# A change to a kernel

A Trainium2 kernel in raw Bass. Each change is traced through the code before it is run; then its result is given, and at the end why.

## The inputs

From the reference program:

~~~python
D_MODEL = 1024
BATCH = 1
SEQ = 512
DEPTH = 2
N_MIXERS = 2
N_POOL_LAYERS = (DEPTH + N_MIXERS - 1) // N_MIXERS
N_MLA_LAYERS = DEPTH // N_MIXERS
EXPAND = 2
POOL_WIDTH = EXPAND * D_MODEL
POOL_WINDOWS = (2, 4, 8, 16)
N_POOL_GROUPS = len(POOL_WINDOWS)
POOL_GROUP = POOL_WIDTH // N_POOL_GROUPS
N_HEADS = 16
QK_NOPE_DIM = 128
QK_ROPE_DIM = 64
QK_HEAD_DIM = QK_NOPE_DIM + QK_ROPE_DIM
V_HEAD_DIM = 128
Q_LORA_RANK = 384
KV_LORA_RANK = 256
MLA_WIDTH = N_HEADS * V_HEAD_DIM
MLA_IN_WIDTH = Q_LORA_RANK + KV_LORA_RANK + QK_ROPE_DIM + MLA_WIDTH
ROPE_THETA = 10000.0
Q_BLOCK = 128
EPS = 1e-6
DEPTH_2 = 1
ATT_PATTERNS = ((128, 1), (512, 4), (2048, 16))
ATT_GROUPS = len(ATT_PATTERNS)
ATT_HEADS = 8
ATT_HEAD_DIM = 64
ATT_WIDTH = ATT_HEADS * ATT_HEAD_DIM
ATT_BLOCK = 128
RWKV_WIDTH = D_MODEL
RWKV_HEAD_DIM = 64
RWKV_HEADS = RWKV_WIDTH // RWKV_HEAD_DIM
DECAY_LORA = 64
AAA_LORA = 64
GATE_LORA = 160
D_FF = 2816
CONV_WIDTH = 3
N_BRANCHES = 2
RMS_EPS = 1e-6
def setup_inputs(seed=0):
    out = dict(first_inputs(seed))
    for name, value in second_inputs(seed + 1).items():
        if name != "x":
            out[name + "_2"] = value
    return out
def setup_inputs(seed=0):
    import zlib
    import numpy as np
    out = dict(_drawn_inputs(seed))
    spreads = {}
    factors = {'pool_norm': 3.812,
     'pool_scale': 6.007,
     'mla_norm': 8.0,
     'mla_q_norm': 8.0,
     'mla_kv_norm': 8.0,
     'b_ada_2': 2.833,
     'norm1_w_2': 6.232,
     'b_gate_2': 8.0,
     'w2_2': 173.986,
     'a0_2': 8.0,
     'k_k_2': 200.0,
     'k_a_2': 8.0,
     'lnx_w_2': 200.0,
     'lnx_b_2': 200.0,
     'norm2_w_2': 29.568,
     'conv_b_2': 64.0,
     'w0_2': 7.651,
     'w_att_out_2': 2.76}
    for name, (base, spread) in spreads.items():
        noise = np.random.default_rng([zlib.crc32(name.encode()), seed]).standard_normal(out[name].shape)
        drawn = base * np.exp(spread * noise) if base else spread * noise
        out[name] = __import__('jax').numpy.asarray(drawn.astype(out[name].dtype))
    for name, factor in factors.items():
        out[name] = (out[name] * factor).astype(out[name].dtype)
    return out
~~~

## The kernel

This version passes the check below. Parts that the changes do not touch are left out, as marked.

~~~python
from contextlib import ExitStack, nullcontext
import numpy as np
import concourse.bass as bass
from concourse import mybir
P = 128
S = 512
D = 1024
DT = D // P
EPS = 1e-6
POOL_WINDOWS = (2, 4, 8, 16)
PAD = 16
HEADS = 16
# ... lines 13 to 18 left out
ATT_HEADS, ATT_DIM = 8, 64
# ... lines 20 to 28 left out
DOWN_K = (8, 8, 6)
# ... lines 30 to 40 left out
AX = mybir.AxisListType
ds = bass.ds
# ... lines 43 to 48 left out
for _name, _rows in VEC_ROWS:
# ... lines 50 to 55 left out
STRIP0 = {}
for _name, _n, _m in STREAM:
    STRIP0[_name] = sum(n * m for _, n, m in STREAM[:len(STRIP0)])
FILLS = {"pool": (12,) * 4, "pool_out": (2,) * 4, "lat": (2, 1, 2, 1), "mz": (4,) * 4, "heads": (16,) * 4,
         "mla_out": (2,) * 4, "att": (9,) * 4, "lora": (1, 0, 1, 1), "rkv": (8, 8, 8, 0), "mix": (8,) * 4,
         "wo": (2,) * 4, "up": (11,) * 4, "down": (2,) * 4}
FILL0 = {}
for _name, _n, _m in STREAM:
    FILL0[_name] = tuple(sum(FILLS[p][b] for p, _, _ in STREAM[:len(FILL0)]) for b in range(4))
ADA_W = 128
# ... lines 66 to 77 stand in the diff
        return (i * 2 + (before + 1)) * 16
    if j % 2 == 0 and STRIP0[ph] > STRIP0["rkv"]:
        before += PAIRS
    return (i * (m // 2) + before) * 16
# ... lines 82 to 123 left out
def build(nc, a, out):
    with ExitStack() as ctx:
# ... lines 126 to 128 left out
        def sem(name):
            if name not in sems:
                sems[name] = ctx.enter_context(nc.semaphore(name))
            return sems[name]
        bank = [ctx.enter_context(nc.psum_tensor(f"bank{b}", [P, S], F32)) for b in range(8)]
        scratch = nc.dram_tensor("stat_scratch", [4, S * ATT_HEADS], F32, kind="Internal").ap()
        raw = [sb(f"raw{b}", [P, 2048]) for b in range(2)]
        whi = [sb(f"whi{b}", [P, 2048], F32R) for b in range(2)]
        wlo = [sb(f"wlo{b}", [P, 2048], F32R) for b in range(2)]
        xT = sb("xT", [P, DT * S])
        hbuf = sb("hbuf", [P, 2 * DT * S], F32R)
        sq = sb("sq", [P, 2 * S])
        hf = sb("hf", [P, 2 * S])
        inv = sb("inv", [P, S])
        vec = sb("vec", [P, VEC_ALL])
        ident = sb("ident", [P, P])
        ones = sb("ones", [P, P])
# ... lines 146 to 156 left out
        ada, gain1, gain2 = cinv[:, 0:48], cinv[:, 48:56], cinv[:, 56:64]
        spare = sb("spare", [P, 1])
        eps_c = sb("eps_c", [P, 1])
# ... lines 160 to 163 left out
        def tile(buf, i):
            return buf[:, i * S:(i + 1) * S]
        def dtile(buf, i):
            return buf[:, ds(i * S, S)]
        def col(name, i):
            return vec[:, VEC0[name] + i:VEC0[name] + i + 1]
# ... lines 170 to 209 left out
        with ExitStack() as st:
# ... lines 211 to 225 left out
            with ExitStack() as st2:
                yr = sb("yr", [P, PAIRS * S], F32, st2)
                with ExitStack() as st3:
# ... lines 229 to 262 left out
                    IW = [tile(sq, h) for h in range(2)]
                    IU = [tile(hf, h) for h in range(2)]
# ... lines 265 to 279 left out
        V, A, G, M = nc.vector, nc.scalar, nc.gpsimd, nc.tensor
        products_done, raw_split = sem("products_done"), sem("raw_split")
        raw_loaded = [sem(f"raw_loaded{b}") for b in range(2)]
        evac = [sem(f"bank_taken{b}") for b in range(4)]
# ... lines 284 to 287 left out
        def out_tile_taken(ph, t):
            b = (t // 2 % 2) * 2 + t % 2
            return evac[b], fill(ph, b) + t // 4 + 1
# ... lines 291 to 367 left out
                    sp.wait_ge(sem("norm.lo"), NORM0["n_kv"]["lo"] + 2)
# ... lines 369 to 403 left out
        def _(pool):
# ... lines 405 to 443 left out
            for ph, n, m in STREAM:
                with phase_loop(pool, n) as i:
                    for j in range(m):
                        s = STRIP0[ph] + i * m + j
                        par = j % 2
                        _, K, W = strip_source(ph, i, j)
                        pool.wait_ge(raw_loaded[par], loaded_value(ph, i, j, m))
                        pool.wait_ge(products_done, done_value(s, 1) - 4)
# ... lines 452 to 454 left out
                        if ph == "heads" and j == 0:
# ... lines 456 to 463 left out
                            for r_, h_, l_ in parts:
                                last = G.tensor_tensor(l_, r_, f32(h_), ALU.subtract)
                            last.then_inc(raw_split, 1)
# ... lines 467 to 469 left out
                        G.tensor_tensor(l, r, f32(h), ALU.subtract).then_inc(raw_split, 1)
                    if ph == "heads":
                        for q in range(ADA_N):
                            if q == 0:
                                pool.wait_ge(sem("ada.col"), i + 1)
                            pool.wait_ge(sem("ada.c"), i * ADA_N + q + 1)
                            take_wait()
                            buf = adaw[q % 3]
                            for half in (4 * ADA_W, 2 * ADA_W, ADA_W):
                                pool.drain()
                                to = buf[:, 0:half] if half > ADA_W else adaacc[:, q * ADA_W:(q + 1) * ADA_W]
# ... lines 481 to 535 stand in the diff
        lat_out = [(tile(latH, d), tile(latL, d)) for d in range(5)]
# ... lines 537 to 549 stand in the diff
                    if half_at is not None and k + 1 == half_at:
                        mm.then_inc(products_done, 1)
                return mm
            def strip_ready(s):
                pe.wait_ge(raw_split, split_value(s))
            def bank_free(ph, b, n):
                if isinstance(n, int) and fill(ph, b) + n == 0:
                    return
# ... lines 558 to 568 stand in the diff
                    for nn in range(2):
                        for half in range(2):
                            strip_ready(STRIP0[ph] + i * 4 + nn * 2 + half)
                            for j in range(2):
                                b = nn * 2 + j
                                if half == 0:
                                    bank_free(ph, b, i)
                                product(bank[b][:, :], half, 256, j * P, P, acts[half * 8:half * 8 + 8],
                                        first=(half == 0), last=(half == 1)).then_inc(products_done, 1)
            pe.wait_ge(sem("consts"), 1)
            pe.wait_ge(sem("x_loaded"), 16)
            for d in range(DT):
                if d >= 2:
                    pe.wait_ge(sem("xt.taken"), d - 1)
# ... lines 583 to 585 left out
                mm.then_inc(sem("xt.t"), 1)
# ... lines 587 to 592 left out
            for g in range(4):
                s0 = STRIP0["pool"] + g * 6
                for j in range(4):
                    two_tiles("pool", s0 + j, j % 2, 3 * g + j // 2, h_out,
                              ready=(sem("norm.lo"), NORM0["n_pool"]["lo"] + 1) if g == 0 and j == 0 else None)
                for j in range(2):
                    two_tiles("pool", s0 + 4 + j, j, 3 * g + 2, pool_acts,
                              ready=(sem("pool.lo"), 4 * g + 1) if j == 0 else None)
            out_product("pool_out", [(tile(y1H, k), tile(y1L, k)) for k in range(16)], sem("pool.ylo"))
            pe_norm(pe, "n_mla", DT)
            for j in range(4):
                s, par, w = STRIP0["lat"] + j, j % 2, LAT[j][1]
                ready = (sem("norm.lo"), NORM0["n_mla"]["lo"] + 1) if j == 0 else None
# ... lines 606 to 618 left out
            pe.wait_ge(sem("norm.lo"), NORM0["n_q"]["lo"] + 3)
            pe.wait_ge(sem("norm.lo"), NORM0["n_kv"]["lo"] + 2)
# ... lines 621 to 623 left out
            with pe.Fori(0, 8) as i:
# ... lines 625 to 659 left out
                def scores(u):
# ... lines 661 to 664 left out
                    dst = score_bank[u % 3]
# ... lines 666 to 700 left out
                pe.wait_ge(sem("ada.acc"), i * ADA_N + (ADA_N + 3))
                bank_free("heads", 3, i * 2 + 1)
                for t in range(6):
                    mm = M.matmul(bank[3][:, t:t + 1], adaacc[:, t * P:(t + 1) * P], ones[:, 0:1],
                                  start=True, stop=True)
# ... lines 706 to 713 stand in the diff
                for kind in range(2):
                    for j in range(2):
                        two_tiles("att", sg + kind * 2 + j, j, 3 * g + kind, h_out,
                                  ready=(sem("norm.lo"), NORM0["n_1"]["lo"] + 1) if g == 0 and kind == 0 and j == 0 else None)
                for j in range(2):
                    strip_ready(sg + 4 + j)
                    for hv in range(2):
                        b = j * 2 + hv
                        bank_free("att", b, 3 * g + 2)
                        for t in range(2):
                            blk = hv * 2 + t
                            dst = bank[b][:, t * 256:(t + 1) * 256]
                            for k in range(DT):
# ... lines 727 to 730 left out
                                wh, wl = whi[j][:, k * 256:(k + 1) * 256], wlo[j][:, k * 256:(k + 1) * 256]
# ... lines 732 to 734 left out
                        mm.then_inc(products_done, 1)
# ... lines 736 to 739 left out
                def scores(u):
                    h, blocks = units[u]
                    U = units_before + u
                    if U >= 2:
                        pe.wait_ge(sem("att.exp"), U - 1)
                    dst, rows = bank[4 + U % 2], slice((h % 2) * 64, (h % 2) * 64 + 64)
                    for qb, kb0, nk, c0 in att_rows(blocks):
                        w = nk * P
                        mask = neg_dil[:, :] if g == 2 else neg_band[:, (2 - nk) * P:2 * P]
                        base = (h // 2) * S
# ... lines 750 to 753 left out
                def turned(u):
                    U = units_before + u
# ... lines 756 to 762 left out
                def values(u):
                    h, blocks = units[u]
                    U = units_before + u
# ... lines 766 to 863 left out
                tiles = {"D": IN4, "N4": IN4, "Z": IN4, "DA": IA4, "A4": IA4, "N2": IA8, "A8": IA8,
                         "A2": IE, "E": IE, "U": IU, "W": IW}
# ... lines 866 to 910 left out
            def solution(p, c):
# ... lines 912 to 916 left out
                mm.then_inc(sem("sq.sa"), 1)
            def state_result(p, par, c):
                cs = slice(c * P, (c + 1) * P)
                pe.wait_ge(sem("sq.se"), p * 4 + c + 1)
                if c < 3:
                    M.matmul(bank[6][:, 0:64], bN[par][:, cs], sapad[:, 0:64], start=True, stop=True,
                             skip_group_check=True)
                    M.matmul(bank[6][:, 64:P], bN[par][:, cs], sapad[:, 192:256], start=False, stop=True,
                             skip_group_check=True)
                    for h in range(2):
                        mm = M.matmul(bank[6][:, h * 64:h * 64 + 64], kN[par][:, cs],
                                      vpad[par][:, c * 256 + h * 192:c * 256 + h * 192 + 64],
                                      start=False, stop=True, skip_group_check=True)
                    if c > 0:
                        mm = M.matmul(bank[6][:, 0:P], ident[:, :], state[:, :], start=False, stop=True,
                                      skip_group_check=True)
                    mm.then_inc(sem("sq.s"), 1)
                for h in range(2):
                    mm = M.matmul(bank[7][:, cs], sapad[:, h * P:(h + 1) * P], Gqb[h][:, cs], start=False,
                                  stop=True, skip_group_check=True)
                if c == 3:
                    mm.then_inc(sem("sq.y"), 1)
            def gate(p):
# ... lines 940 to 949 left out
                M.matmul(bank[5][:, :], same[64][:, :], kN[par][:, :], start=True, stop=True).then_inc(sem("gn.v"), 1)
            def pair(p, par, follows, more):
                grams(p, par, follows)
# ... lines 953 to 961 stand in the diff
                solution(p, 1)
                state_result(p, par, 1)
                right_side(p, par, 2)
# ... lines 965 to 967 left out
                state_result(p, par, 2)
# ... lines 969 to 996 left out
            with pe.Fori(0, 4) as i:
# ... lines 998 to 1000 left out
                pe.wait_ge(sem("mx.lo"), 12)
# ... lines 1002 to 1006 left out
                    two_tiles("wo", STRIP0["wo"] + i * 2 + j, j, i, mix_acts)
            pe_norm(pe, "n_2", DT)
            with pe.Fori(0, 11) as i:
                for j in range(2):
                    two_tiles("up", STRIP0["up"] + i * 2 + j, j, i, h_out,
                              ready=(sem("norm.lo"), NORM0["n_2"]["lo"] + 1) if j == 0 else None)
            pe.wait_ge(sem("up.lo"), FT)
            with pe.Fori(0, 2) as i:
                for nn in range(2):
                    for kk_ in range(3):
                        j6 = nn * 3 + kk_
                        k0 = sum(DOWN_K[:kk_])
                        acts = [(tile(fH, k), tile(fL, k)) for k in range(k0, k0 + DOWN_K[kk_])]
                        strip_ready(STRIP0["down"] + i * 6 + j6)
                        for j in range(2):
                            b = nn * 2 + j
                            if kk_ == 0:
                                bank_free("down", b, i)
# ... lines 1025 to 1036 stand in the diff
        @block.scalar
        def _(act):
            act.wait_ge(sem("vecrow_zero"), 1)
            for row, n, w, src in vec_dmas:
                c0 = row // P * P
                act.dma_start(vecrow[row % P:row % P + n, c0:c0 + w], src).then_inc(sem("vec_loaded"), 16)
            for d in range(DT):
                act.wait_ge(sem("xt.t"), d + 1)
                A.copy(xt[d], bank[5 + d % 2][:, :]).then_inc(sem("xt.taken"), 1)
            def product_ready(s, half):
                act.wait_ge(products_done, done_value(s, half))
            act.drain()
            act_norm(act, "n_pool", xt, D, lambda e, d: e.wait_ge(sem("xt.taken"), d + 1), h_out)
            for g in range(4):
                s0 = STRIP0["pool"] + 6 * g
                for t in range(4):
# ... lines 1053 to 1056 left out
                    A.copy(upad[n % 2][:, PAD:PAD + S], bank[t][:, :]).then_inc(evac[t], 1)
# ... lines 1058 to 1062 left out
            act_norm(act, "n_mla", xt, D, lambda e, d: e.wait_ge(*out_tile_taken("pool_out", d)), h_out)
            act.wait_ge(sem("norm.lo"), NORM0["n_mla"]["lo"] + DT)
# ... lines 1065 to 1067 left out
            for t, (s, half, b) in enumerate(((0, 0, 0), (0, 1, 1), (1, 0, 2), (1, 1, 3), (2, 1, 0))):
                product_ready(s0 + s, half)
                A.copy(lat_t[t], bank[b][:, :]).then_inc(evac[b], 1)
            act.wait_ge(sem("trig.r"), 1)
            A.activation(sinT[:, :], tile(ang, 0), ACT.Sin).then_inc(sem("trig.s"), 1)
            A.activation(tile(ang, 1), tile(ang, 0), ACT.Sin, scale=0.5).then_inc(sem("trig.s"), 1)
# ... lines 1074 to 1083 left out
            act.wait_ge(sem("norm.lo"), NORM0["n_kv"]["lo"] + 2)
            act.wait_ge(sem("krope"), 1)
            score_bank, turn_bank = (bank[4], bank[5], bank[0]), (bank[6], bank[1])
            with act.Fori(0, 8) as i:
                sq_ = STRIP0["heads"] + i * 2
                product_ready(sq_, 0)
                for h in range(2):
                    A.copy(tile(qT, h), bank[h][:, :]).then_inc(evac[h], 1)
                product_ready(sq_ + 1, 0)
                for h, b in ((0, 3), (1, 0)):
                    A.activation(tile(kT, h), bank[b][:, :], ACT.Copy, scale=QK_SCALE).then_inc(evac[b], 1)
                product_ready(sq_ + 1, 1)
                for b in (1, 2):
                    A.copy(vN[:, (b - 1) * 512:b * 512], bank[b][:, :]).then_inc(evac[b], 1)
# ... lines 1098 to 1110 left out
                def upper_part(h):
                    act.wait_ge(sem("m.y"), i * 2 + h + 1)
                    A.copy(dtile(y2H, i * 2 + h), dtile(zm, i * 2 + h)).then_inc(sem("m.hi"), 1)
# ... lines 1114 to 1117 left out
                        exponentials(u + 2)
                    take_turned(u)
                    if u == 6:
                        upper_part(0)
# ... lines 1122 to 1129 stand in the diff
                sg = STRIP0["att"] + g * 6
                for kind, dst in ((0, aq), (1, ak)):
                    for t in range(4):
                        product_ready(sg + kind * 2 + t // 2, t % 2)
                        o, x = tile(dst, t), bank[t][:, :]
                        if g:
                            o, x = o.rearrange("p (b q) -> p b q", b=4), x.rearrange("p (q b) -> p b q", b=4)
                        A.activation(o, x, ACT.Copy, scale=ATT_DIM ** -0.5 if kind == 0 else 1.0)\
# ... lines 1138 to 1141 left out
                for j in range(2):
                    for hv in range(2):
# ... lines 1144 to 1146 left out
                        for par in range(2):
                            cp = A.copy(av6[:, 2 * hv:2 * hv + 2, 2 * j:2 * j + 2, par, par, :], x[:, :, :, par, :])
                        cp.then_inc(evac[b], 1)
                units = att_units(g)
                def take_pair(u):
                    h = units[u][0]
                    act.wait_ge(sem("att.pv"), units_before + u + 1)
                    A.copy(tile(num[g], h // 2), bank[7][:, :]).then_inc(sem("att.num"), 1)
                def pair_ends(u):
                    return units[u][0] % 2 == 1 and (u + 1 == len(units) or units[u + 1][0] != units[u][0])
                for u in range(len(units) + 2):
                    if u < len(units):
                        h, blocks = units[u]
                        U = units_before + u
# ... lines 1161 to 1263 left out
            def pair(p, par, more):
# ... lines 1265 to 1289 left out
                act.wait_ge(sem("sq.y"), p + 1)
                A.activation(aT[par][:, :], bank[7][:, :], ACT.Copy, scale=SCAN_SCALE ** -2).then_inc(sem("gn.y"), 1)
# ... lines 1292 to 1294 left out
                A.activation(kN[par][:, :], rT[par][:, :], ACT.Square).then_inc(sem("gn.q"), 1)
# ... lines 1296 to 1314 left out
            act.wait_ge(sem("norm.lo"), NORM0["n_1"]["lo"] + DT)
            for k in range(12):
                src, dst = (tile(at, k), tile(atH, k)) if k < 4 else (tile(yr, k - 4), tile(rH, k - 4))
                A.copy(dst, src).then_inc(sem("mx.hi"), 1)
            with act.Fori(0, 4) as i:
                s0 = STRIP0["mix"] + i * 4
                for j, buf in enumerate((sq, hf)):
                    for half in range(2):
                        act.wait_ge(sem("mx.lo2"), i * 2 + 1)
# ... lines 1324 to 1330 stand in the diff
                s0 = STRIP0["up"] + i * 2
                for t in range(4):
                    act.wait_ge(sem("up.conv"), i * 4 + t + 1)
                    product_ready(s0 + t // 2, t % 2)
                    A.copy(cpad[t % 2][:, 2:2 + S], bank[t][:, :]).then_inc(evac[t], 1)
# ... lines 1336 to 1342 stand in the diff
                if t >= 2:
                    act.wait_ge(sem(f"out_stored{t % 2}"), 16)
                A.copy(yout[t % 2][:, half * S:(half + 1) * S], bank[4 + q % 2][:, :]).then_inc(sem("fin.out"), 1)
        @block.vector
        def _(dve):
            def product_ready(s, half):
                dve.wait_ge(products_done, done_value(s, half))
            def split(hi, lo, x):
                V.tensor_copy(hi, x)
# ... lines 1352 to 1372 left out
            V.tensor_scalar(neg_dil[:, :], tmp_mask[:, :], BIG, -BIG, ALU.mult, ALU.add).then_inc(sem("masks"), 1)
            dve.wait_ge(sem("vec.t"), 1)
            V.tensor_copy(vec[:, :], bank[4][:, 0:VEC_ALL]).then_inc(sem("vec.ready"), 1)
# ... lines 1376 to 1383 left out
            for g, w in enumerate(POOL_WINDOWS):
                s0 = STRIP0["pool"] + 6 * g
                for t in range(4):
# ... lines 1387 to 1401 left out
                    if g >= 1 and t == 0:
                        product_ready(s0 - 1, 1)
                    split(tile(poolH, t), tile(poolL, t), mean).then_inc(sem("pool.lo"), 1)
                    dve.drain()
                for t in range(4):
                    product_ready(s0 + 4 + t // 2, t % 2)
                    dve.wait_ge(evac[t], 3 * g + 2)
                    y = tmp[t % 2][:, 0:S]
                    V.scalar_tensor_tensor(y, bank[t][:, :], col("pool_scale", 4 * g + t), tile(zp, t),
                                           ALU.mult, ALU.mult).then_inc(evac[t], 1)
# ... lines 1412 to 1427 stand in the diff
            dve.drain()
            V.tensor_scalar(a0_, a0_, invf[:, 0:1], None, ALU.mult)
            dve.drain()
            V.tensor_scalar(a1_, a0_, 1.0 / (2.0 * np.pi), ROUND, ALU.mult, ALU.add)
            dve.drain()
            V.tensor_scalar(a1_, a1_, ROUND, None, ALU.subtract)
            for part in TWO_PI:
                dve.drain()
                V.scalar_tensor_tensor(a0_, a1_, -part, a0_, ALU.mult, ALU.add)
# ... lines 1437 to 1445 left out
            def rotate(x, t, turned, rows):
                V.tensor_tensor(t, x[0:rows, :], cosT[0:rows, :], ALU.mult)
                for q in range(0, rows, 32):
                    o = q ^ 32
                    last = V.tensor_tensor(turned[q:q + 32, :], x[o:o + 32, :], sinT[q:q + 32, :], ALU.mult)
# ... lines 1451 to 1464 left out
            with dve.Fori(0, 8) as i:
# ... lines 1466 to 1474 left out
                rotate(bank[2], tile(sq, 0), tile(sq, 1), P).then_inc(evac[2], 1)
                dve.drain()
                V.tensor_tensor(qrope[:, :], tile(sq, 0), tile(sq, 1), ALU.add).then_inc(sem("qrope"), 1)
# ... lines 1478 to 1493 left out
                def lower_part(h):
                    dve.wait_ge(sem("m.hi"), i * 2 + h + 1)
                    V.tensor_tensor(dtile(y2L, i * 2 + h), dtile(zm, i * 2 + h), f32(dtile(y2H, i * 2 + h)),
                                    ALU.subtract).then_inc(sem("m.lo"), 1)
# ... lines 1498 to 1506 left out
                        gated(0)
                lower_part(0)
                gated(1)
# ... lines 1510 to 1516 stand in the diff
            for gain, name, c0 in ((gain1, "norm1_w_2", DT), (gain2, "norm2_w_2", 4 * DT)):
# ... lines 1518 to 1527 stand in the diff
            for g in range(3):
                units = att_units(g)
                def maxima(u):
                    h, blocks = units[u]
                    U = units_before + u
# ... lines 1533 to 1535 left out
                    for run in runs:
                        qb, _, nk, c0 = run[0]
# ... lines 1538 to 1540 left out
                        last = V.tensor_reduce(nmax[:, m0:m0 + (n - 1) * ATT_HEADS + 1:ATT_HEADS], x, AX.X, ALU.max,
                                               negate=True)
                    last.then_inc(sem("att.max"), 1)
                def take_turned(u):
                    U = units_before + u
# ... lines 1546 to 1564 left out
            for g in range(3):
                last = V.tensor_tensor(facs[g], zden[:, :], negs[g], ALU.subtract)
# ... lines 1567 to 1577 left out
            for g in range(3):
                last = V.tensor_tensor(facs[g], facs[g], zden[:, :], ALU.mult)
# ... lines 1580 to 1682 left out
            def pair(p, par, follows, more):
# ... lines 1684 to 1702 left out
                for k, step in enumerate(INVERSE):
                    for h in range(2):
                        waited = False
                        for which, (_, _, by, to, part) in enumerate(step["mm"]):
# ... lines 1707 to 1713 left out
                            if to == "A2":
                                last = V.tensor_copy(IE[h][:, :], x)
                            else:
                                dst = columns(IU[h] if to == "+U" else IW[h], part)
                                last = V.tensor_tensor(dst, x, dst, ALU.add)
# ... lines 1719 to 1743 left out
            for k in range(12):
                src, hi, lo = (tile(at, k), tile(atH, k), tile(atL, k)) if k < 4 else \
                    (tile(yr, k - 4), tile(rH, k - 4), tile(rL, k - 4))
                dve.wait_ge(sem("mx.hi"), k + 1)
                V.tensor_tensor(lo, src, f32(hi), ALU.subtract).then_inc(sem("mx.lo"), 1)
            dve.drain()
            with dve.Fori(0, 4) as i:
                s0 = STRIP0["mix"] + i * 4
                for half in range(2):
                    dve.wait_ge(evac[half], fill("mix", half) + i * 2 + 1)
                    product_ready(s0 + 2, half)
                    V.tensor_tensor(tile(sq, half), bank[half][:, :], tile(sq, half), ALU.mult).then_inc(evac[half], 1)
                for half in range(2):
                    b = 2 + half
                    dve.wait_ge(evac[b], fill("mix", b) + i * 2 + 1)
                    product_ready(s0 + 3, half)
                    V.tensor_tensor(tile(hf, half), bank[b][:, :], tile(hf, half), ALU.mult).then_inc(evac[b], 1)
                    dve.drain()
                    V.tensor_tensor(tile(sq, half), tile(sq, half), tile(hf, half), ALU.add)
# ... lines 1763 to 1778 stand in the diff
            dve.drain()
            cw, cb = VEC0["conv_w_2"], VEC0["conv_b_2"]
            with dve.Fori(0, 11) as i:
                for t in range(4):
                    n = i * 2 + (FT if t >= 2 else 0) + t % 2
                    u, acc = cpad[t % 2], tile(sq if t < 2 else hf, t % 2)
                    wt = [vec[:, ds(n + (cw + 2 * FT * j), 1)] for j in range(3)]
# ... lines 1786 to 1790 left out
                    V.scalar_tensor_tensor(acc, u[:, 2:S + 2], wt[2], acc, ALU.mult, ALU.add)\
                        .then_inc(sem("up.conv"), 1)
                    if t >= 2:
                        j = t - 2
                        dve.drain()
                        dve.wait_ge(sem("up.silu"), i * 2 + j + 1)
                        V.tensor_tensor(acc, acc, tile(sq, j), ALU.mult)
# ... lines 1798 to 1812 stand in the diff
        "r_k_2", "lnx_w_2", "lnx_b_2", "w_att_out_2", "w_rwkv_out_2", "w_o_2", "norm2_w_2", "w_up_2", "conv_w_2",
        "conv_b_2", "w_down_2", "norm_f_w_2"]
def kernel(**inputs):
# ... lines 1816 to 1829 left out
~~~

## The check

Each version is built for the chip and then run in the instruction-level simulator with its race detector on. The run must end, and the outputs must be finite and agree with the reference within bounds. A version can fail by a data race, a semaphore race, a deadlock, NaN or inf, wrong values, a read of memory that it has not written, or a refusal by the build. The simulator fills memory that was never written with NaN and refuses most reads of bytes that still belong to an earlier tile.

## Change 1, to the kernel above

~~~diff
--- before.py
+++ after.py
@@ -66,12 +66,11 @@
 ADA_N = 6 * D // 8 // ADA_W
 RAW_CREDIT = 2
 SPLIT_CREDIT = 4
-NORMS = [("n_pool", DT, True), ("n_mla", DT, True), ("n_q", 3, True), ("n_kv", 2, True), ("n_fin", DT, False),
-         ("n_1", DT, True), ("n_2", DT, True), ("n_out", DT, False)]
-NORM0 = {}
-for _k, (_name, _, _) in enumerate(NORMS):
-    _all, _split = sum(n for _, n, _ in NORMS[:_k]), sum(n for _, n, o in NORMS[:_k] if o)
-    NORM0[_name] = {"sq": _all, "sum": _all, "hf": _all, "rms": _k, "hi": _split, "lo": _split}
+NORM_COUNTS = ("sq", "sum", "rms", "hf", "lo")
+NORMS = [("n_pool", DT, 1, 1, DT, DT), ("n_mla", DT, 1, 1, DT, DT), ("n_q", 3, 1, 1, 3, 3), ("n_kv", 2, 1, 1, 2, 2),
+         ("n_fin", 2 * DT, 2, 1, 0, 0), ("n_1", 0, 0, 1, DT, DT), ("n_2", DT, 1, 1, DT, DT), ("n_out", DT, 1, 1, DT, 0)]
+NORM0 = {row[0]: {c: sum(r[1 + n] for r in NORMS[:k]) for n, c in enumerate(NORM_COUNTS)}
+         for k, row in enumerate(NORMS)}
 def loaded_value(ph, i, j, m):
     before = STRIP0[ph] // 2 + j // 2 + 1
     if ph == "rkv" and j == 0:
@@ -481,55 +480,70 @@
                                 add = G.tensor_tensor(to, buf[:, 0:half], buf[:, half:2 * half], ALU.add)
                             add.then_inc(sem("ada.acc"), 1)
                             pool.drain()
-        def act_norm(act, name, srcs, width, src_ready, outs):
-            n = len(srcs)
-            for d in range(n):
+        def act_squares(act, name, srcs, src_ready, gains=None):
+            each = 2 if gains else 1
+            for d, x in enumerate(srcs):
                 src_ready(act, d)
-                if d >= 2:
-                    act.wait_ge(sem("norm.sum"), NORM0[name]["sum"] + d - 1)
-                A.activation(tile(sq, d % 2), srcs[d], ACT.Square).then_inc(sem("norm.sq"), 1)
-            act.wait_ge(sem("norm.sum"), NORM0[name]["sum"] + n)
-            A.activation(inv[:, :], bank[7][:, :], ACT.Sqrt, scale=1.0 / width, bias=eps_c[:, 0:1])\
-                .then_inc(sem("norm.rms"), 1)
-            if outs:
-                for d in range(n):
-                    act.wait_ge(sem("norm.hf"), NORM0[name]["hf"] + d + 1)
-                    A.copy(outs[d][0], tile(hf, d % 2)).then_inc(sem("norm.hi"), 1)
+                base = NORM0[name]["sq"] + each * d
+                for n in range(each):
+                    b = n if gains else d % 2
+                    if d >= (1 if gains else 2):
+                        act.wait_ge(sem("norm.acc"), base + n - 1)
+                    A.activation(tile(sq, b), x, ACT.Square, scale=gains[d] if n else 1.0)\
+                        .then_inc(sem("norm.sq"), 1)
+        def act_rms(act, name, width, out_, src):
+            if name != "n_1":
+                act.wait_ge(sem("norm.sum"), NORM0[name]["sum"] + 1)
+            A.activation(out_, src, ACT.Sqrt, scale=1.0 / width, bias=eps_c[:, 0:1]).then_inc(sem("norm.rms"), 1)
+        def act_upper(act, name, outs, shifts=None):
+            for d, (hi, _) in enumerate(outs):
+                act.wait_ge(sem("norm.hf"), NORM0[name]["hf"] + d + 1)
+                if shifts is None:
+                    cp = A.copy(hi, tile(hf, d % 2))
+                else:
+                    cp = A.activation(hi, tile(hf, d % 2), ACT.Identity, bias=shifts[d])
+                cp.then_inc(sem("norm.hi"), 1)
+        def act_norm(act, name, srcs, width, src_ready, outs, shifts=None):
+            act_squares(act, name, srcs, src_ready)
+            act_rms(act, name, width, inv[:, :], bank[7][:, :])
+            act_upper(act, name, outs, shifts)
         def pe_norm(pe, name, n):
-            for d in range(n):
-                pe.wait_ge(sem("norm.sq"), NORM0[name]["sq"] + d + 1)
-                M.matmul(bank[7][:, :], ones[:, :], tile(sq, d % 2), start=(d == 0), stop=(d == n - 1))\
-                    .then_inc(sem("norm.sum"), 1)
-        def dve_norm(dve, name, srcs, gains, outs, shifts=None):
-            n = len(srcs)
+            pe.wait_ge(sem("norm.acc"), NORM0[name]["sq"] + n)
+            M.matmul(bank[7][:, :], ones[:, :], inv[:, :], start=True, stop=True).then_inc(sem("norm.sum"), 1)
+        def add_squares(dve, name, d, which=None):
+            dve.wait_ge(sem("norm.sq"), NORM0[name]["sq"] + (d if which is None else 2 * d + which) + 1)
+            acc, x = (tile(hf, 0) if which else inv[:, :]), tile(sq, d % 2 if which is None else which)
+            dve.drain()
+            add = V.tensor_tensor(acc, acc, x, ALU.add) if d else V.tensor_copy(acc, x)
+            add.then_inc(sem("norm.acc"), 1)
+        def dve_inverse(dve, name):
             dve.wait_ge(sem("norm.rms"), NORM0[name]["rms"] + 1)
             V.reciprocal(inv[:, :], inv[:, :])
             dve.drain()
-            if not outs:
-                for d in range(n):
-                    V.scalar_tensor_tensor(srcs[d], srcs[d], gains[d], inv[:, :], ALU.mult, ALU.mult)\
-                        .then_inc(sem("norm.hf"), 1)
-                return
+        def dve_split(dve, name, srcs, gains, outs, shifts=None):
+            n = len(srcs)
             def normed(d):
                 if d >= 2:
-                    dve.wait_ge(sem("norm.hi"), NORM0[name]["hi"] + d - 1)
-                if shifts is None:
-                    V.scalar_tensor_tensor(tile(hf, d % 2), srcs[d], gains[d], inv[:, :], ALU.mult, ALU.mult)\
-                        .then_inc(sem("norm.hf"), 1)
-                else:
-                    V.scalar_tensor_tensor(tile(hf, d % 2), srcs[d], gains[d], inv[:, :], ALU.mult, ALU.mult)
-                    dve.drain()
-                    V.tensor_scalar(tile(hf, d % 2), tile(hf, d % 2), shifts[d], None, ALU.add)\
-                        .then_inc(sem("norm.hf"), 1)
+                    dve.wait_ge(sem("norm.hi"), NORM0[name]["lo"] + d - 1)
+                V.scalar_tensor_tensor(tile(hf, d % 2), srcs[d], gains[d], inv[:, :], ALU.mult, ALU.mult)\
+                    .then_inc(sem("norm.hf"), 1)
             normed(0)
             for d in range(n):
                 if d + 1 < n:
                     normed(d + 1)
                 dve.drain()
-                dve.wait_ge(sem("norm.hi"), NORM0[name]["hi"] + d + 1)
-                V.tensor_tensor(outs[d][1], tile(hf, d % 2), f32(outs[d][0]), ALU.subtract)\
-                    .then_inc(sem("norm.lo"), 1)
-                dve.drain()
+                dve.wait_ge(sem("norm.hi"), NORM0[name]["lo"] + d + 1)
+                x, (hi, lo) = tile(hf, d % 2), outs[d]
+                low = V.tensor_tensor(lo, x, f32(hi), ALU.subtract) if shifts is None else \
+                    V.scalar_tensor_tensor(lo, x, shifts[d], f32(hi), ALU.add, ALU.subtract)
+                low.then_inc(sem("norm.lo"), 1)
+                dve.drain()
+        def dve_norm(dve, name, srcs, gains, outs, shifts=None, added=False):
+            if not added:
+                for d in range(len(srcs)):
+                    add_squares(dve, name, d)
+            dve_inverse(dve, name)
+            dve_split(dve, name, srcs, gains, outs, shifts)
         xt = [tile(xT, d) for d in range(DT)]
         h_out = [(hH[d], hL[d]) for d in range(DT)]
         lat_t = [tile(lat, d) for d in range(5)]
@@ -537,13 +551,11 @@
         cols = lambda name, n: [col(name, d) for d in range(n)]
         @block.tensor
         def _(pe):
-            def product(dst, slot, W, c0, cw, acts, first=True, last=True, ready=None, half_at=None):
+            def product(dst, slot, W, c0, cw, acts, first=True, last=True, half_at=None):
                 n = len(acts)
                 for k in range(n):
                     wh = whi[slot][:, k * W + c0:k * W + c0 + cw]
                     wl = wlo[slot][:, k * W + c0:k * W + c0 + cw]
-                    if ready is not None:
-                        pe.wait_ge(ready[0], ready[1] + k)
                     M.matmul(dst, wh, acts[k][0], start=(first and k == 0), stop=False)
                     M.matmul(dst, wh, acts[k][1], start=False, stop=False)
                     mm = M.matmul(dst, wl, acts[k][0], start=False, stop=(last and k == n - 1))
@@ -558,11 +570,24 @@
                 pe.wait_ge(evac[b], fill(ph, b) + n)
             def two_tiles(ph, s, par, n, acts, ready=None):
                 strip_ready(s)
+                if ready is not None:
+                    for j in range(2):
+                        bank_free(ph, par * 2 + j, n)
+                    for k in range(len(acts)):
+                        pe.wait_ge(ready[0], ready[1] + k)
+                        for j in range(2):
+                            dst, c0 = bank[par * 2 + j][:, :], k * 256 + j * P
+                            wh, wl = whi[par][:, c0:c0 + P], wlo[par][:, c0:c0 + P]
+                            M.matmul(dst, wh, acts[k][0], start=(k == 0), stop=False)
+                            M.matmul(dst, wh, acts[k][1], start=False, stop=False)
+                            mm = M.matmul(dst, wl, acts[k][0], start=False, stop=(k == len(acts) - 1))
+                            if k == len(acts) - 1:
+                                mm.then_inc(products_done, 1)
+                    return
                 for j in range(2):
                     b = par * 2 + j
                     bank_free(ph, b, n)
-                    product(bank[b][:, :], par, 256, j * P, P, acts, ready=ready if j == 0 else None)\
-                        .then_inc(products_done, 1)
+                    product(bank[b][:, :], par, 256, j * P, P, acts).then_inc(products_done, 1)
             def out_product(ph, acts, ready):
                 pe.wait_ge(ready, 16)
                 with pe.Fori(0, 2) as i:
@@ -706,8 +731,8 @@
                 mm.then_inc(sem("ada.col"), 1)
                 values(1)
             out_product("mla_out", [(y2H[:, k * S:(k + 1) * S], tile(y2L, k)) for k in range(16)], sem("m.lo"))
-            pe_norm(pe, "n_fin", DT)
-            pe_norm(pe, "n_1", DT)
+            pe_norm(pe, "n_fin", 2 * DT)
+            M.matmul(bank[6][:, :], ones[:, :], tile(hf, 0), start=True, stop=True).then_inc(sem("norm.sum"), 1)
             units_before = 0
             for g in range(3):
                 sg = STRIP0["att"] + g * 6
@@ -953,9 +978,9 @@
                 inverse(p, more)
                 right_side(p, par, 0)
                 solution(p, 0)
+                state_result(p, par, 0)
                 if more:
                     lora_products(p + 1)
-                state_result(p, par, 0)
                 right_side(p, par, 1)
                 if more:
                     key_norms(p + 1)
@@ -1025,12 +1050,13 @@
                             product(bank[b][:, :], j6 % 2, 256, j * P, P, acts, first=(kk_ == 0),
                                     last=(kk_ == 2)).then_inc(products_done, 1)
             pe_norm(pe, "n_out", DT)
-            pe.wait_ge(sem("norm.hf"), NORM0["n_out"]["hf"] + DT)
             for q in range(8):
                 t, half = q // 2, q % 2
                 if q >= 2:
                     pe.wait_ge(sem("fin.out"), q - 1)
                 for d in range(4):
+                    if q < 2:
+                        pe.wait_ge(sem("norm.hf"), NORM0["n_out"]["hf"] + half * 4 + d + 1)
                     mm = M.transpose(bank[4 + q % 2][:, d * P:(d + 1) * P],
                                      xT[:, (half * 4 + d) * S + t * P:(half * 4 + d) * S + (t + 1) * P], ident[:, :])
                 mm.then_inc(sem("fin.t"), 1)
@@ -1122,8 +1148,12 @@
                 act.wait_ge(sem("ada.col"), i + 2)
                 A.copy(ada[:, ds(i * 6, 6)], bank[3][:, 0:6]).then_inc(evac[3], 1)
                 upper_part(1)
-            act_norm(act, "n_fin", xt, D, lambda e, d: e.wait_ge(*out_tile_taken("mla_out", d)), None)
-            act_norm(act, "n_1", xt, D, lambda e, d: e.wait_ge(sem("norm.hf"), NORM0["n_fin"]["hf"] + d + 1), h_out)
+            act_squares(act, "n_fin", xt, lambda e, d: e.wait_ge(*out_tile_taken("mla_out", d)),
+                        cols("final_norm", DT))
+            act_rms(act, "n_fin", D, inv[:, :], bank[7][:, :])
+            act.wait_ge(sem("fin.ms"), 1)
+            act_rms(act, "n_1", D, tile(hf, 0), tile(hf, 1))
+            act_upper(act, "n_1", h_out, [ada[:, d:d + 1] for d in range(DT)])
             act.wait_ge(sem("norm.lo"), NORM0["n_1"]["lo"] + DT)
             units_before = 0
             for g in range(3):
@@ -1324,7 +1354,8 @@
                         product_ready(s0 + j, half)
                         A.activation(tile(buf, half), bank[2 * j + half][:, :], ACT.Sigmoid,
                                      bias=dcol("b_gate_2", i * 2 + (j * DT + half))).then_inc(evac[2 * j + half], 1)
-            act_norm(act, "n_2", xt, D, lambda e, d: e.wait_ge(*out_tile_taken("wo", d)), h_out)
+            act_norm(act, "n_2", xt, D, lambda e, d: e.wait_ge(*out_tile_taken("wo", d)), h_out,
+                     [ada[:, 3 * DT + d:3 * DT + d + 1] for d in range(DT)])
             act.wait_ge(sem("norm.lo"), NORM0["n_2"]["lo"] + DT)
             act.wait_ge(sem("up.zero"), 1)
             with act.Fori(0, 11) as i:
@@ -1336,7 +1367,7 @@
                     if t >= 2:
                         act.wait_ge(sem("up.conv"), i * 4 + t + 1)
                         A.activation(tile(sq, t - 2), tile(sq, t - 2), ACT.Silu).then_inc(sem("up.silu"), 1)
-            act_norm(act, "n_out", xt, D, lambda e, d: e.wait_ge(*out_tile_taken("down", d)), None)
+            act_norm(act, "n_out", xt, D, lambda e, d: e.wait_ge(*out_tile_taken("down", d)), [])
             for q in range(8):
                 t, half = q // 2, q % 2
                 act.wait_ge(sem("fin.t"), q + 1)
@@ -1412,16 +1443,20 @@
                     dve.drain()
                     split(tile(y1H, 4 * g + t), tile(y1L, 4 * g + t), y).then_inc(sem("pool.ylo"), 1)
                     dve.drain()
-            def residual(ph):
-                with dve.Fori(0, 2) as i:
-                    for nn in range(2):
-                        for j in range(2):
-                            product_ready(STRIP0[ph] + i * 4 + nn * 2 + 1, j)
-                            x = dtile(xT, i * 4 + nn * 2 + j)
-                            V.tensor_tensor(x, bank[nn * 2 + j][:, :], x, ALU.add).then_inc(evac[nn * 2 + j], 1)
-            residual("pool_out")
-            dve.drain()
-            dve_norm(dve, "n_mla", xt, cols("mla_norm", DT), h_out)
+            def residual(ph, strips, last, name, gate=None, squares=(None,)):
+                for t in range(DT):
+                    product_ready(STRIP0[ph] + t // 4 * 2 * strips + t // 2 % 2 * strips + last, t % 2)
+                    b = t // 2 % 2 * 2 + t % 2
+                    add = V.tensor_tensor(xt[t], bank[b][:, :], xt[t], ALU.add) if gate is None else \
+                        V.scalar_tensor_tensor(xt[t], bank[b][:, :], ada[:, gate + t:gate + t + 1], xt[t],
+                                               ALU.mult, ALU.add)
+                    add.then_inc(evac[b], 1)
+                    for d in [t - 1] * (t > 0) + [t] * (t == DT - 1):
+                        for which in squares:
+                            add_squares(dve, name, d, which)
+            residual("pool_out", 2, 1, "n_mla")
+            dve.drain()
+            dve_norm(dve, "n_mla", xt, cols("mla_norm", DT), h_out, added=True)
             dve.wait_ge(sem("pos_loaded"), 32)
             a0_, a1_, a2_ = [tile(ang, n) for n in range(3)]
             V.tensor_copy(a0_, posi[:, :])
@@ -1510,7 +1545,6 @@
                 dve.drain()
                 lower_part(1)
             dve.drain()
-            residual("mla_out")
             dve.wait_ge(evac[3], fill("heads", 3) + 16)
             V.tensor_tensor(ada[:, :], ada[:, :], vec[:, VEC0["b_ada_2"]:VEC0["b_ada_2"] + 48], ALU.add)
             dve.drain()
@@ -1518,10 +1552,20 @@
                 V.scalar_tensor_tensor(gain[:, :], ada[:, c0:c0 + DT], 1.0, vec[:, VEC0[name]:VEC0[name] + DT],
                                        ALU.add, ALU.mult)
             dve.drain()
-            dve_norm(dve, "n_fin", xt, cols("final_norm", DT), None)
-            dve.drain()
-            dve_norm(dve, "n_1", xt, [gain1[:, d:d + 1] for d in range(DT)], h_out,
-                     [ada[:, d:d + 1] for d in range(DT)])
+            residual("mla_out", 2, 1, "n_fin", squares=(0, 1))
+            dve_inverse(dve, "n_fin")
+            dve.wait_ge(sem("norm.sum"), NORM0["n_fin"]["sum"] + 2)
+            V.tensor_tensor(tile(hf, 1), bank[6][:, :], inv[:, :], ALU.mult)
+            dve.drain()
+            V.tensor_tensor(tile(hf, 1), tile(hf, 1), inv[:, :], ALU.mult).then_inc(sem("fin.ms"), 1)
+            for d in range(DT):
+                V.scalar_tensor_tensor(xt[d], xt[d], col("final_norm", d), inv[:, :], ALU.mult, ALU.mult)
+            dve.wait_ge(sem("norm.rms"), NORM0["n_1"]["rms"] + 1)
+            dve.drain()
+            V.reciprocal(inv[:, :], tile(hf, 0))
+            dve.drain()
+            dve_split(dve, "n_1", xt, [gain1[:, d:d + 1] for d in range(DT)], h_out,
+                      [ada[:, d:d + 1] for d in range(DT)])
             dve.drain()
             V.memset(av[:, :], 0.0).then_inc(sem("att.vz"), 1)
             units_before = 0
@@ -1763,16 +1807,10 @@
                     dve.drain()
                     split(dtile(mixH, i * 2 + half), dtile(mixL, i * 2 + half), tile(sq, half))\
                         .then_inc(sem("mx.lo2"), 1)
-            with dve.Fori(0, 2) as i:
-                for j in range(2):
-                    for half in range(2):
-                        product_ready(STRIP0["wo"] + i * 2 + j, half)
-                        b, t = j * 2 + half, i * 4 + (j * 2 + half)
-                        V.scalar_tensor_tensor(dtile(xT, t), bank[b][:, :], ada[:, ds(t + 2 * DT, 1)], dtile(xT, t),
-                                               ALU.mult, ALU.add).then_inc(evac[b], 1)
+            residual("wo", 1, 0, "n_2", 2 * DT)
             dve.drain()
             dve_norm(dve, "n_2", xt, [gain2[:, d:d + 1] for d in range(DT)], h_out,
-                     [ada[:, 3 * DT + d:3 * DT + d + 1] for d in range(DT)])
+                     [ada[:, 3 * DT + d:3 * DT + d + 1] for d in range(DT)], added=True)
             for b in range(2):
                 last = V.memset(cpad[b][:, 0:2], 0.0)
             last.then_inc(sem("up.zero"), 1)
@@ -1798,15 +1836,11 @@
                         dve.drain()
                         split(dtile(fH, i * 2 + j), dtile(fL, i * 2 + j), acc).then_inc(sem("up.lo"), 1)
                 dve.drain()
-            with dve.Fori(0, 2) as i:
-                for nn in range(2):
-                    for half in range(2):
-                        product_ready(STRIP0["down"] + i * 6 + nn * 3 + 2, half)
-                        b, t = nn * 2 + half, i * 4 + (nn * 2 + half)
-                        V.scalar_tensor_tensor(dtile(xT, t), bank[b][:, :], ada[:, ds(t + 5 * DT, 1)], dtile(xT, t),
-                                               ALU.mult, ALU.add).then_inc(evac[b], 1)
-            dve.drain()
-            dve_norm(dve, "n_out", xt, cols("norm_f_w_2", DT), None)
+            residual("down", 3, 2, "n_out", 5 * DT)
+            dve_inverse(dve, "n_out")
+            for d in range(DT):
+                V.scalar_tensor_tensor(xt[d], xt[d], col("norm_f_w_2", d), inv[:, :], ALU.mult, ALU.mult)\
+                    .then_inc(sem("norm.hf"), 1)
 _INS = ["x", "positions", "pool_norm", "pool_w_in", "pool_w_group", "pool_scale", "pool_w_out", "mla_norm", "mla_w_in",
         "mla_q_norm", "mla_w_q_b", "mla_kv_norm", "mla_w_kv_b", "mla_w_out", "final_norm", "c_2", "w_ada_2", "b_ada_2",
         "norm1_w_2", "w_in_2", "b_gate_2", "mu_shift_2", "w0_2", "w2_2", "a0_2", "a2_2", "g2_2", "k_k_2", "k_a_2",
~~~

### Trace

**Step 1: hunks in diff order.**
- `NORMS`/`NORM0`: new counts sq, sum, rms, hf, lo. Key "hi" goes.
- Norm helpers: `act_squares`, `act_rms`, `act_upper`, `add_squares`, `dve_inverse`, `dve_split`. New semaphore `norm.acc`; squares are summed in `inv` (and hf tile 0), with one matmul into bank 7.
- `product` loses `ready`; `two_tiles` with `ready` interleaves two banks over k.
- PE: n_fin gets a second matmul into bank 6; n_1 has none.
- RWKV: `state_result(p, par, 0)` precedes `lora_products`.
- n_out: `norm.hf` waits per transpose.
- ACT: the n_fin/n_1 chain, with shifts in `act_upper` for n_1 and n_2.
- DVE: `residual` unrolled with squares; mla_out's moved after the ada gains; new `fin.ms`.

**Step 2: bases.** sq bases are 0, 8, 16, 19, 21 (n_fin), 37 (n_1), 37 (n_2), 45. Sum bases: n_fin 4, n_2 6, n_out 7. Rms: n_fin 4, n_1 5. Hf: n_1 21, n_2 29, n_out 37. Lo: n_1 21, n_2 29. `norm.hi` is raised once per `outs` entry, the same number as `norm.lo`, so using "lo" for its base is exact; n_fin and n_out raise neither.

**Step 3: sq buffers without gains.** Does ACT overwrite a square before DVE adds it? For d=2 the wait is `norm.acc >= base + 1`, the add of d=0, which used sq 0. For d=7 it is base+6 from n_pool's 0, the add of d=5, also in sq 1. The distance is right.

**Step 4: sq buffers with gains.** For d=1, base is 21+2=23: n=0 waits 22 (first use of sq 0 added), n=1 waits 23 (sq 1 added). For d=7, base is 35, with waits 34 and 35, the two adds of d=6. DVE waits `2*d + which + 1`, matching ACT's order. `which=0` picks `inv`, `which=1` picks hf tile 0, and d=0 copies, so neither accumulator is read unwritten. The `dve.drain()` ahead of each add settles the previous add.

**Step 5: can residual and squares stall each other?** At t=0 DVE adds and raises evac. At t=1 it adds xt[1], raises evac, then waits for the square of tile 0, which needs only evac of tile 0. At t=4 PE needs bank 0's evac, given at t=0. At t=7 both tiles 6 and 7 are summed; ACT's square 7 waits for adds through 5 or 6, issued earlier. No cycle.

**Step 6: unrolled strip indices.** pool_out: `t//4*4 + t//2%2*2 + 1` equals the old `i*4+nn*2+1`. wo at t=7: 2+1+0=3, as `i*2+j`. down at t=7: 6+3+2=11, as `i*6+nn*3+2`. Banks t%4 match. Gate columns 2·DT+t and 5·DT+t match.

**Step 7: `inv` between engines.** PE waits for acc = sq base + n, reads `inv`, raises sum. ACT waits sum+1 and writes `inv`; DVE waits rms+1 and inverts. The next accumulation into `inv` comes later on DVE, behind drains. Ordered both ways. The next norm's matmul rewrites bank 7 only after later ACT squares, which follow ACT's read of bank 7 and its use.

**Step 8: n_fin and n_1.** `pe_norm(pe, "n_fin", 2 * DT)` waits 37, so hf tile 0 is also complete for the bank 6 matmul. Was bank 6 still in use by heads? acc 37 follows ACT squares and DVE adds issued after their heads loops, closing that. ACT's rms waits sum 5. DVE waits rms 5 and sum 6, then reads bank 6, drains, multiplies again and raises `fin.ms`. ACT then writes hf 0: PE's read of it is behind sum 6, carried by `fin.ms`. DVE's xt scaling uses `inv`, which ACT no longer writes. The wait rms 6, a drain, then `reciprocal(inv, hf 0)`, and a drain before `normed(0)` overwrites hf 0. ACT's read of hf 1 finished at rms 6, before `normed(1)`. Attention's reuse of these banks sits behind norm.lo or ACT's later work.

**Step 9: values.** Bank 6 holds Σ(g·x)²; times r² it is Σ(g·x·r)², the square sum of the scaled xt. Dividing by D and adding eps gives the n_1 root. The arithmetic agrees. `scale=gains[d]` is a [P,1] SBUF operand, which the Trainium skill's ScalarE page allows as per-partition scale.

**Step 10: shifts.** ACT writes hi = Identity(hf + shift); DVE writes lo = (hf + shift) − hi through ADD then SUBTRACT. Both form one fp32 sum, then split it. ada is final before norm.hf of n_1, since `V.tensor_tensor(ada…)` now precedes residual and drains. Its wait on evac[3] at fill+16 depends on ACT's heads copies only, not on mla_out. Buffer reuse: `normed(2)` waits hi base+1 and follows lo(0) plus drain.

**Step 11: `two_tiles`.** With `ready`, both banks are claimed first, then each k sends three matmuls per bank. start is at k==0 in each separate bank; the final mm of j=0 and then j=1 each raise `products_done`, so the count stays two and in order. For pool group 3·g+2, banks 0 and 1 need the u and z evacuations, which do not depend on this product. In `up`, evac of the previous trip likewise. The `lat` call lines are left out; `ready` is computed there, and whether it reaches `product` directly is unseen.

**Step 12: RWKV move.** `state_result` waits `sq.se` = p·4+1 before the next LoRA products. Would the producer of `sq.se` need those products first? ACT's and DVE's order there is left out. The printed part shows solution raising `sq.sa` beforehand; no printed line closes a cycle.

**Step 13: tail.** sq and hf at n_2 and n_out: the wo and down products consume every mix or up split before evac allows ACT's first square. For transposes, q=0 waits hf 38 to 41 and q=1 waits 42 to 45; DVE raises eight. Later q reuse finished tiles.

**Step 14: weighing.** No printed line yields a fault. The riskiest new access is ACT's write of hf tile 0 beside PE's read of it, closed by `dve.wait_ge(sem("norm.sum"), …+2)` ahead of `fin.ms`. Residual doubt lies in the unseen `lat` call and the RWKV consumer order. The forecast is a pass.

Verdict before the run: it passes the check (chance of passing: 80 in 100).

### Result

The version passed the check.

## Why change 1 passed

A near version deadlocked:

~~~text
DeadlockException: Deadlock detected!
simulate(): machine quiescent with 51 timeline(s) still parked — deadlock:
  core 0 I-10339: parked on SemWait { wait: SyncWait { sync_type: semaphore, id: 196, ant_name: Some("norm.rms"), wait_mode: sem_ge_imm, wait_value: Some(6), wait_reg: None }, receive_overhead_ns: 11 }
  core 0 I-11856: parked on SemWait { wait: SyncWait { sync_type: semaphore, id: 101, ant_name: Some("raw_split"), wait_mode: sem_ge_reg, wait_value: None, wait_reg: Some("SP_tmp_314") }, receive_overhead_ns: 0 }
[cut]
~~~

From that version to this one:

~~~diff
--- before.py
+++ after.py
@@ -493,5 +493,6 @@
                         .then_inc(sem("norm.sq"), 1)
         def act_rms(act, name, width, out_, src):
-            act.wait_ge(sem("norm.sum"), NORM0[name]["sum"] + 1)
+            if name != "n_1":
+                act.wait_ge(sem("norm.sum"), NORM0[name]["sum"] + 1)
             A.activation(out_, src, ACT.Sqrt, scale=1.0 / width, bias=eps_c[:, 0:1]).then_inc(sem("norm.rms"), 1)
         def act_upper(act, name, outs, shifts=None):
~~~

The easiest place to break was the n_1 root on ACT, because n_1 has no sum product of its own. Its row is `("n_1", 0, 0, 1, DT, DT)`, so its sum base is 1+1+1+1+2 = 6. The two n_fin matmuls bring `norm.sum` to exactly 6. The seventh increment belongs to n_2, which runs later.

In the near version `act_rms` waited for base + 1 = 7 even for n_1. DVE sat at `dve.wait_ge(sem("norm.rms"), NORM0["n_1"]["rms"] + 1)`, base 5 + 1 = 6. That is the value in the message for I-10339, and only this wait asks for 6. It could not go on, so n_2's matmul was never reached. The `raw_split` wait at I-11856 is likely downstream.

The line `if name != "n_1":` skips that wait. Order is kept by `act.wait_ge(sem("fin.ms"), 1)`: DVE raises `fin.ms` only after `NORM0["n_fin"]["sum"] + 2` = 6, so PE's read of `tile(hf, 0)` has ended before ACT overwrites it. The deciding rule comes from the code: a wait for a count whose only producer lies behind it never returns. The message confirms it.

The trace in hindsight. The forecast was right. Step 8 decided it, with the chain sum 6, `fin.ms`, rms 6, and its numbers hold on recount. It did not say that `act_rms` skips its own wait for n_1. Step 2 omitted n_1's sum base of 6, so the trap of a wait for 7 was never tested. The pass shows that this run met no fault at the two open places: the left-out `lat` call in step 11, and the RWKV consumers in step 12, whose lines are also left out. It does not prove their order on a chip; that was not run.

To carry over. When a shared norm helper is reused for a stage that no longer has its own matmul, compute each of its waits for that stage and check that the count is raised before the waiter's dependents, with another wait taking over the ordering.
